# A change to a kernel

A Trainium2 kernel in raw Bass. Each change is traced through the code before it is run; then its result is given, and at the end why.

## The inputs

From the reference program:

~~~python
D_MODEL = 1024
BATCH = 1
SEQ = 256
DEPTH = 2
ATTN_HEADS = 8
ATTN_HEAD_DIM = 64
ATTN_WIDTH = ATTN_HEADS * ATTN_HEAD_DIM
IDX_HEADS = 4
IDX_HEAD_DIM = 64
MAX_TOPK = 256
Q_BLOCK = 128
HGRN_HEADS = 4
HGRN_KEY_DIM = 128
HGRN_VAL_DIM = 128
HGRN_F_WIDTH = HGRN_HEADS * HGRN_KEY_DIM
HGRN_WIDTH = HGRN_HEADS * HGRN_VAL_DIM
HGRN_CHUNK = 64
D_FF = -(-8 * D_MODEL // (3 * 256)) * 256
ROPE_THETA = 10000.0
EPS = 1e-6
IN_WIDTHS = (ATTN_WIDTH, ATTN_WIDTH, ATTN_WIDTH,
             IDX_HEADS * IDX_HEAD_DIM, IDX_HEAD_DIM, IDX_HEADS,
             HGRN_F_WIDTH, HGRN_F_WIDTH, HGRN_WIDTH, HGRN_WIDTH,
             D_MODEL, D_MODEL)
D_IN = sum(IN_WIDTHS)
DEPTH_2 = 1
D_MIX = D_MODEL
ATTN_WIDTH_2 = D_MIX // 2
HEAD_DIM = 64
N_HEADS = ATTN_WIDTH_2 // HEAD_DIM
CONV_WIDTH = D_MIX - ATTN_WIDTH_2
CONV_GROUPS = CONV_WIDTH // HEAD_DIM
CONV_K = 31
D_IN_2 = 3 * ATTN_WIDTH_2 + N_HEADS + 2 * CONV_WIDTH
D_FF_2 = int(math.ceil((8 * D_MODEL / 3) / 256) * 256)
def setup_inputs(seed=0):
    out = dict(first_inputs(seed))
    for name, value in second_inputs(seed + 1).items():
        if name != "x":
            out[name + "_2"] = value
    return out
def setup_inputs(seed=0):
    import zlib
    import numpy as np
    out = dict(_drawn_inputs(seed))
    spreads = {}
    factors = {'norm_mix': 4.07,
     'norm_ffn': 4.4,
     'q_norm': 8.0,
     'k_norm': 8.0,
     'hgrn_norm': 8.0,
     'hgrn_lower_bound': 6.234,
     'conv_b_2': 64.0,
     'conv_ln_g_2': 37.312,
     'conv_ln_b_2': 200.0,
     'mix_pre_g_2': 13.019,
     'mix_post_g_2': 34.224,
     'ffn_pre_g_2': 27.312,
     'ffn_post_g_2': 36.6,
     'ada_b_2': 4.0}
    for name, (base, spread) in spreads.items():
        noise = np.random.default_rng([zlib.crc32(name.encode()), seed]).standard_normal(out[name].shape)
        drawn = base * np.exp(spread * noise) if base else spread * noise
        out[name] = __import__('jax').numpy.asarray(drawn.astype(out[name].dtype))
    for name, factor in factors.items():
        out[name] = (out[name] * factor).astype(out[name].dtype)
    return out
~~~

## The kernel

This version passes the check below. Parts that the changes do not touch are left out, as marked.

~~~python
import math
from contextlib import ExitStack
import numpy as np
import concourse.bass as bass
from concourse import mybir
F32 = mybir.dt.float32
F32R = mybir.dt.float32r
I32 = mybir.dt.int32
U8 = mybir.dt.uint8
ALU = mybir.AluOpType
ACT = mybir.ActivationFunctionType
AX = mybir.AxisListType.X
P = 128
D = 1024
T = 256
NT = T // P
KC = D // P
DH = 64
H = 8
IH = 4
TOPK = 64
RH = 4
CH = 64
# ... lines 24 to 29 stand in the diff
TAKEN = -3e38
LEVELS = (1, 2, 4, 8, 16, 32, 64)
LEVEL_BANK = (2, 3, 1, 2, 3, 0, 1, 2)
RAW = 6
SPL = 3
UC = 256
COLS = {}
for _name, _n in (("norm_mix", 16), ("norm_ffn", 16), ("hgrn_norm", 2), ("lb", 8), ("mix_pre", 8), ("mix_post", 8),
                  ("ffn_pre", 8), ("ffn_post", 8), ("ada_b", 48), ("conv_b", 4), ("ln_g", 4), ("ln_b", 4),
                  ("c", 8), ("conv_w", 4 * CONV_K), ("b_f", 1)):
    COLS[_name] = (sum(n for _, n in COLS.values()), _n)
NPAR = sum(n for _, n in COLS.values())
# ... lines 42 to 47 left out
PADW = T + CONV_K - 1
# ... lines 49 to 77 left out
UNITS = plan_units()
# ... lines 79 to 109 left out
    count, bank, last, out, free_at = {"act": 0, "dve": 0, "gu": 0}, 0, {}, [], []
# ... lines 111 to 135 left out
def build(nc, a, out):
    base = (nc.sbuf_base + 31) // 32 * 32
    def at(name, shape, dt, off_kb):
        return nc.alloc_sbuf_tensor_at(name, shape, dt, offset=base + int(off_kb * 1024))[:]
# ... lines 140 to 145 left out
    hn = at("h_norm", [P, KC, T], F32, 120)
# ... lines 147 to 204 left out
    gu = at("gu", [P, 512], F32, 187)
    gu_h = [at(f"gu_hi{i}", [P, 2, T], F32R, 189 + 2 * i) for i in range(2)]
# ... lines 207 to 213 stand in the diff
    lfa = at("f_abs", [8, T], F32, 152)
    lfm = at("f_min", [8, T], F32, 153)
# ... lines 216 to 219 left out
    yg = at("y_gained", [P, 4, 512], F32, 136)
    gain_row = [at("mixer_gain_row", [P, D], F32, 159), at("ffn_gain_row", [P, D], F32, 163)]
    gain_dram = nc.dram_tensor("gain_rows_in_dram", (2, D), F32, kind="Internal").ap()
    xn = at("x_tm_normed", [P, 4, 512], F32, 167)
    top = [base + 199 * 1024]
    def small(name, shape, dt=F32):
# ... lines 226 to 228 left out
    par = small("params", [P, NPAR])
# ... lines 230 to 232 left out
    ones = small("ones", [P, P])
# ... lines 234 to 247 left out
    gain = small("gain2", [P, 4, KC])
# ... lines 249 to 257 left out
    def pc(name, i=0, n=1):
        o = COLS[name][0] + i
        return par[:, o:o + n]
    S = [nc.alloc_psum_tensor(f"stream{i}", [P, 512], F32)[:] for i in range(4)]
    A = [nc.alloc_psum_tensor(f"steps{i}", [P, 512], F32)[:] for i in range(4)]
    sem = nc.alloc_semaphore
    class Event:
        def __init__(self, name, n=1):
            self.sem, self.n, self.seen = sem(name), n, 0
        def at(self, b, i=0):
            return self.sem, b * self.n + i + 1
        def upto(self, b):
            return self.sem, (b + 1) * self.n
# ... lines 271 to 273 left out
        def step(self):
            self.count += 1
            self.last = (self.sem, self.count)
            return self.sem, 1
        def mark(self, event):
            event.seen += 1
            self.last = (event.sem, event.seen)
            return event.sem, 1
# ... lines 282 to 289 left out
    gains_in, par_in, masks_in, out_done = sem("gains_in"), sem("params_in"), sem("masks_in"), sem("out_done")
    ones_set, cact_set = Event("ones_set"), Event("cact_set")
# ... lines 292 to 298 stand in the diff
    x_new = Event("x_updated", 4)
    y_copied = Event("y2_copied", 4)
    x2_new = Event("x2_updated", 4)
    gains_out, gain_row_in = sem("gains_written_out"), [sem("mixer_gain_row_in"), sem("ffn_gain_row_in")]
    x_turned, x_set, o_sq2, o_rs2 = Event("x_turned", 4), Event("x_tm_set", 4), Event("out_squares", 4), Event("out_rstd", 2)
    x_scaled, x_sq2, x_ms2 = Event("x_tm_scaled_by_act", 2), Event("x_tm_squares"), Event("x_tm_mean_squares")
    p_part, x_rs, x_norm, h_turned = Event("out_part", 3), Event("x_tm_rstd"), Event("x_tm_normed_set", 2), Event("h_turned", 4)
    ada_hi, ada_lo = sem("ada_hi"), sem("ada_lo")
    ada_read = Event("modulation_read", len(ADA_GROUPS))
    evac["mod"] = ada_read.sem
    gains_set, ones_rounded = Event("gains_set"), Event("ones_rounded")
    sh_hi, sh_lo, v_sig, g_silu = (Event(n) for n in ("shift_hi", "shift_lo", "value_gate_set", "shifted_silu_set"))
    i_rot, i_t, iT_set = Event("index_rotated", 2), Event("index_transposed", 2), Event("index_T_set", 2)
    s_mm, s_relu, s_used, s_sel = (Event(n, k) for n, k in (
        ("score_products", 2), ("score_relu", 2), ("relu_used", 2), ("selected", 2)))
# ... lines 314 to 320 stand in the diff
        Event(n, k) for n, k in (
            ("keys_set", 1), ("decayed", 8),
            ("pair_products", 10), ("recurrence_out", 2), ("o_squares", 2), ("o_sum", 2), ("o_rstd", 2),
            ("yh_set", 1), ("yh_hi_set", 1), ("yh_lo_set", 1), ("pairs_taken", 5), ("blocks_copied", 3)))
    k_long, k_pack = Event("keys_decayed", 6), Event("keys_packed", 7)
    flip_set = Event("reversed_ident_set")
    r_back, r_back_set = Event("values_turned_back"), Event("values_reversed")
    r_diag, m_half = Event("diagonals_taken", 2), Event("merge_half", 2)
    g_sig, g_scaled = Event("gates_set", 2), Event("gates_scaled", 3)
    f_act, q_act, hg_act = Event("forget_set", 2), Event("hgrn_q_set", 2), Event("hgrn_gate_set", 2)
    g_mix, g_hi, g_lo = Event("mixed", 4), Event("mixed_hi", 4), Event("mixed_lo", 4)
# ... lines 332 to 338 stand in the diff
        Event(n, k) for n, k in (
            ("f_parts", 1), ("cum_set", 1), ("conv_folded", 1), ("conv_sum", 1), ("conv_mean", 1),
# ... lines 341 to 345 left out
        return next(m for m, u in enumerate(UNITS) if u[1] == b and u[2] == name and u[0] in ("tm", "tw", "fm"))
# ... lines 347 to 349 left out
        return 2048 if UNITS[m][0] in ("down", "merge", "tout") else (4 if UNITS[m][0] == "tw" else KC) * ncols(m)
    def bank(m, i=0):
# ... lines 352 to 358 stand in the diff
    sum_x, rest_x, rs_x = den[:, 0, 4:8], den[:, 1, 2:4], mx[:, 0, 0:2]
    def logit_bank(B, h):
# ... lines 361 to 371 left out
    def load_ada(sp, i):
        b, j = i // ADA_LAYER, i % ADA_LAYER
        if j == 0:
            sp.wait_ge(unit_done, UOUT[b])
            sp.wait_ge(*g_lo.at(b, 3))
        if i >= 2:
            sp.wait_ge(ada_summed, i - 1)
        sp.dma_start(ada_raw[i % 2].rearrange("p (k n) -> p k n", n=UC), block_cols(a["ada_w_2"], 0, UC * i, UC))\
            .then_inc(ada_landed[i % 2], 16)
    def load(sp, m):
        slot, done = raw[m % RAW], landed[m % RAW]
        if m >= RAW:
            sp.wait_ge(*lo_at(m - RAW))
        kind, b, name, c, w = UNITS[m]
        if kind == "merge":
            half = slot.rearrange("p (k n) -> p k n", n=UC)
            sp.dma_start(half[:, 0:4, :], block_cols(a["w_proj_attn"], b, c, w)).then_inc(done, 16)
            sp.dma_start(half[:, 4:8, :], block_cols(a["w_proj_hgrn"], b, c, w)).then_inc(done, 16)
        elif kind in ("down", "tout"):
            src = a["w_ffn_out"][b] if b < 2 else a["w_ffn_out_2"][0] if kind == "down" else a["w_o_2"][0]
            sp.dma_start(slot.rearrange("p (k n) -> p k n", n=D),
                         src.rearrange("(k p) n -> p k n", p=P)[:, 2 * name:2 * name + 2, :]).then_inc(done, 16)
        else:
            src = {"tm": "w_in", "tw": "w_in", "fm": "w_in", "out": "w_out", "gate": "w_ffn_in", "up": "w_ffn_in"}[kind]
            if b == 2:
                src = {"w_in": "w_in_2", "w_out": "w_o_2", "w_ffn_in": "w_ffn_in_2"}[src]
            ks = slice(0, KC) if kind != "tw" else slice(0, 4) if first_half(UNITS[m]) else slice(4, 8)
            sp.dma_start(slot[:, 0:held(m)].rearrange("p (k n) -> p k n", n=w),
                         block_cols(a[src], 0 if b == 2 else b, c, w)[:, ks, :]).then_inc(done, 16)
# ... lines 401 to 403 left out
    def _(sp):
# ... lines 405 to 408 left out
        sp.dma_start(con, a["consts"]).then_inc(par_in, 16)
        sp.dma_start(posi, a["positions"]).then_inc(par_in, 16)
        sp.dma_start(gqk.rearrange("p l i d -> p (l i d)"), a["gqk"]).then_inc(par_in, 16)
        for m in range(2, len(UNITS)):
            load(sp, m)
            if m == 4:
                sp.dma_start(mskf, a["masks"]).then_inc(masks_in, 16)
            if m in ADA_AFTER:
                load_ada(sp, ADA_AFTER[m])
# ... lines 418 to 424 stand in the diff
                for i in range(2):
                    sp.dma_start(gain_row[i], gain_dram[i:i + 1, :].broadcast_to([P, D]))\
                        .then_inc(gain_row_in[i], 16)
        for j in range(4):
            sp.wait_ge(*x2_new.at(1, j))
            sp.dma_start(out[P * (j // 2):P * (j // 2) + P, 512 * (j % 2):512 * (j % 2) + 512], x_tm[:, j, :])\
                .then_inc(out_done, 16)
        sp.wait_ge(out_done, 64)
    @block.tensor
    def _(pe):
# ... lines 435 to 469 left out
        def stream(count, before=None, between=None):
            for _ in range(count):
                m = cur[0]
                cur[0] += 1
                kind, b, name, _, _ = UNITS[m]
# ... lines 475 to 561 left out
        def modulation(b, g):
# ... lines 563 to 567 left out
            for n, j in enumerate(ADA_GROUPS[g]):
                pe.wait_ge(ada_lo, ADA_LAYER * b + j + 1)
                dst = S[3][:, UC * n:UC * n + UC]
# ... lines 571 to 580 stand in the diff
                mm = pe.matmul(A[0][:, 0:T], ones, hn[:, k, :], start=k == 0, stop=k == KC - 1)
            if j == 3:
                mm.then_inc(n_ms.sem, 1)
        def normed(ni, pairs=range(4)):
            return {2 * j: [n_lo.at(NTH_NORM[ni], j)] for j in pairs}
        def gained(ni, pairs=range(4)):
            return {2 * j: [x_lo.at(ni, j)] for j in pairs}
        def transposes(dst_banks, src, ev, chunks):
# ... lines 589 to 594 left out
        def attend(b, qt, free):
# ... lines 596 to 600 left out
            for n, h in enumerate(HEAD_ORDER):
# ... lines 602 to 604 left out
                o = DH * (h % 2)
                dst = logit_bank(B, h)[:, 0:n_s]
                if b == 2:
# ... lines 608 to 614 stand in the diff
            for h in range(H):
                if h % 2 == 0:
# ... lines 617 to 649 left out
            yield
        def last_chunk():
# ... lines 652 to 663 stand in the diff
            for c in range(4):
                mm = pe.transpose(A[j][:, P * c:P * c + P], xT[:, 4 * (j % 2) + c, P * (j // 2):P * (j // 2) + P],
# ... lines 666 to 676 left out
        def high_parts_first():
# ... lines 678 to 684 left out
            for j in range(4):
                pairs = [(n, k) for n in range(2) for k in (2 * j, 2 * j + 1)]
# ... lines 687 to 733 left out
        def mixer(b):
            ni = 2 * b
# ... lines 736 to 741 left out
            pe.wait_ge(*n_rs.at(ni))
# ... lines 743 to 780 left out
            second = attend(b, 1, [a_y.at(b, 0)])
# ... lines 782 to 857 left out
        second = attend(2, 1, [a_pte.at(2, 1)])
        taps = last_chunk()
# ... lines 860 to 862 left out
        next(first)
        stream(1)
# ... lines 865 to 871 stand in the diff
        next(taps)
        next(second)
        pe.wait_ge(*c_fold.at(0))
        mm = pe.matmul(conv_bank[:, T:2 * T], ones, hn2[:, 0, :], start=True, stop=True)
        mm.then_inc(c_ms.sem, 1)
        next(second)
        next(second)
        stream(1)
        pe.wait_ge(*c_fold2.at(0))
        mm = pe.matmul(conv_bank[:, 0:T], ones, scr[:, 0, :], start=True, stop=True)
# ... lines 882 to 885 left out
    def _(act):
        lane = Lane("act_lane")
        cur = [0]
        act.dma_start(par, a["params"]).then_inc(gains_in, 16)
# ... lines 890 to 892 left out
        def f(out_, in_, func, **kw):
            return act.activation(out_, in_, func, **kw)
# ... lines 895 to 902 left out
        def step():
            cur[0] += 1
# ... lines 905 to 919 left out
        def rstd(dst, src, n, ev_in, ev_out, load=True):
# ... lines 921 to 923 left out
            f(dst, src, ACT.Ln, scale=1.0 / n, bias=eps[0:dst.shape[0], :]).then_inc(*lane.step())
# ... lines 925 to 928 left out
        def shifted_in(dst, m, func, event):
            act.wait_ge(*evacuated(m))
            for c in range(2):
                ins = f(dst[:, c, :], dst[:, c, :], func, bias=sbias[:, 0, c:c + 1])
                ins.then_inc(*(lane.mark(event) if c else lane.step()))
        def gained_hi(ni, g, j):
            dst = hh if ni in (0, 2) else xg_h if ni < 4 else xs_h[:, :, 0:T]
            for k in (2 * j, 2 * j + 1):
                ins = f(dst[:, k, :], xT[:, k, :], ACT.Copy, scale=g(k))
                ins.then_inc(*(lane.mark(x_hi) if k % 2 else lane.step()))
        def square(ni, j):
            f(hn[:, 2 * j:2 * j + 2, :], xT[:, 2 * j:2 * j + 2, :], ACT.Square).then_inc(*lane.mark(n_sq))
        def normed_hi(ni):
            for j in range(4):
                act.wait_ge(*n_hn.at(NTH_NORM[ni], j))
                if ni < 4:
                    f(hh[:, 2 * j:2 * j + 2, :], hn[:, 2 * j:2 * j + 2, :], ACT.Copy).then_inc(*lane.mark(n_hi))
                else:
                    for k in (2 * j, 2 * j + 1):
                        ins = f(hh[:, k, :], hn[:, k, :], ACT.Identity, bias=mod[:, 3 * (ni - 4), k:k + 1])
                        ins.then_inc(*(lane.mark(n_hi) if k % 2 else lane.step()))
# ... lines 950 to 952 left out
        def row_factor(dst, sums, rest, t, event):
            act.wait_ge(*lane.last)
            f(rest[:, t:t + 1], sums[:, 2 * t:2 * t + 1], ACT.Identity, scale=1.0 / D, bias=eps).then_inc(*lane.step())
# ... lines 956 to 969 left out
        def mixer_out():
# ... lines 971 to 986 left out
            for j in range(4):
                if j == 2:
                    act.wait_ge(*h_turned.at(0, 2))
                    for k in (4, 5):
                        f(hn2[:, k, :], A[2][:, T * (k % 2):T * (k % 2) + T], ACT.Identity, scale=gain[:, 1, k:k + 1],
                          bias=mod[:, 3, k:k + 1]).then_inc(*lane.step())
# ... lines 993 to 1002 left out
        def attend(b, qt):
# ... lines 1004 to 1006 left out
            for h in range(H):
                scale = qsc[:, H * qt + h:H * qt + h + 1] if b < 2 else SCALE
                ins = f(pr[:, h, 0:n_s], pr[:, h, 0:n_s], ACT.Exp, scale=scale, bias=mx[:, qt, h:h + 1],
# ... lines 1010 to 1070 left out
        def wide_evac(dst, c=0):
            for t in range(NT):
                how = dict(scale=rs_t[:, t:t + 1]) if scaled_after(UNITS[here()]) else {}
                ins = f(dst[:, t, :], bank(here(), t)[:, c:c + dst.shape[2]], ACT.Copy, **how)
                ins.then_inc(*(emptied() if t == NT - 1 else lane.step()))
        def mixer(b, x_ready):
# ... lines 1077 to 1126 left out
            for qt in range(NT):
# ... lines 1128 to 1131 left out
                for i in range(2):
                    src = (A[2 + i] if qt == 0 else A[i]).rearrange("p (c t) -> p c t", c=2)
                    ins = f(rel.rearrange("p (c i) t -> p i c t", i=2)[:, i, :, 0:n_s], src[:, :, 0:n_s], ACT.Relu,
# ... lines 1135 to 1160 left out
            first, second = attend(b, 0), attend(b, 1)
# ... lines 1162 to 1186 left out
            def pack(i):
                h = 2 ** i
                for t in range(NT):
                    src, dst = (x.rearrange("p c (n two h) -> p c n two h", two=2, h=h)[:, :, :, t, :] for x in (hk[:, t], kp[i % 2]))
                    ins = f(dst, src, ACT.Copy)
# ... lines 1192 to 1240 left out
            for i in range(2):
                act.wait_ge(*r_var.at(b, i))
                f(halves[i], A[i], ACT.Ln, scale=1.0 / P, bias=eps).then_inc(*lane.step())
# ... lines 1244 to 1273 left out
        for j in range(4):
            act.wait_ge(*x_new.at(1, j))
            gained_hi(4, lambda k: gain[:, 0, k:k + 1], j)
            if j:
                square(4, j - 1)
        square(4, 3)
# ... lines 1280 to 1289 stand in the diff
        tick(2)
        act.preload_act_table_set("natural_log_exp_and_others")
        unit_in()
        z = bank(here())[0:8, 0:T]
        bf = pc("b_f")[0:8, :]
        f(lfa, z, ACT.Abs, bias=bf).then_inc(*lane.step())
# ... lines 1296 to 1298 left out
        f(lfa, lfa, ACT.Ln, bias=1.0).then_inc(*lane.mark(c_f))
# ... lines 1300 to 1305 left out
        f(qa[DH:DH + H], ident[DH:DH + H, DH:DH + H].unsqueeze(2).broadcast_to([H, H, T]), ACT.Copy).then_inc(*lane.step())
        act.wait_ge(*c_cum.at(0))
        f(ka[DH:DH + H], lfa.unsqueeze(1).broadcast_to([H, H, T]), ACT.Copy, scale=-1.0 / SCALE).then_inc(*lane.mark(c_rows))
        act.wait_ge(*n_lo.upto(NTH_NORM[4]))
        for i, dst in enumerate((qa, ka)):
            for j in range(2):
                step()
                unit_in()
                for n in range(2):
                    ins = f(dst[0:DH, 4 * j + n:4 * j + 4:2, :], b2(here())[DH * n:DH * n + DH], ACT.Copy)
                    ins.then_inc(*(emptied() if n else lane.step()))
# ... lines 1317 to 1324 left out
        first, second = attend(2, 0), attend(2, 1)
        next(first)
        for j in range(2):
            step()
            unit_in()
            f(v[:, :, UC * j:UC * j + UC], b2(here()), ACT.Copy).then_inc(*emptied())
# ... lines 1331 to 1350 stand in the diff
            f(cv[:, c, :], cv[:, c, :], ACT.Silu, bias=pc("ln_b", c)).then_inc(*lane.mark(c_act))
            act.wait_ge(*lane.last)
            f(yc_h[:, c, :], cv[:, c, :], ACT.Copy).then_inc(*lane.mark(c_hi))
# ... lines 1354 to 1361 left out
    def _(dve):
        lane = Lane("dve_lane")
        cur = [0]
        tt, ts_, stt = dve.tensor_tensor, dve.tensor_scalar, dve.scalar_tensor_tensor
# ... lines 1366 to 1375 left out
        def step():
            cur[0] += 1
# ... lines 1378 to 1380 left out
        def tick(n=1):
            for _ in range(n):
# ... lines 1383 to 1386 left out
        def unit_in(m=None):
            dve.wait_ge(unit_done, (here() if m is None else m) + 1)
# ... lines 1389 to 1397 stand in the diff
               xs_h[:, :, T:T + 2].bitcast(F32), ALU.subtract).then_inc(*lane.mark(sh_lo))
        def shifted_evac(dst, i, done):
# ... lines 1400 to 1402 left out
            for c in range(2):
                ins = dve.tensor_copy(sbias[:, i, c:c + 1], bank(here(), c)[:, T:T + 1])
                ins.then_inc(*(emptied() if c and done else lane.step()))
        def gained_lo(ni, g, j):
            hi, lo = (hh, hl) if ni in (0, 2) else (xg_h, xg_l) if ni < 4 else (xs_h[:, :, 0:T], xs_l[:, :, 0:T])
            dve.wait_ge(*x_hi.at(ni, j))
# ... lines 1409 to 1417 stand in the diff
                .then_inc(*emptied())
        def normalise(ni, g, shift=None):
            def low(j):
                dve.wait_ge(*n_hi.at(NTH_NORM[ni], j))
                if shift:
                    for k in (2 * j, 2 * j + 1):
                        ins = stt(hl[:, k, :], hn[:, k, :], shift(k), hh[:, k, :].bitcast(F32), ALU.add, ALU.subtract)
                        ins.then_inc(*(lane.mark(n_lo) if k % 2 else lane.step()))
# ... lines 1426 to 1428 left out
            dve.wait_ge(*n_rs.at(ni))
            for k in range(KC):
                ins = stt(hn[:, k, :], xT[:, k, :], g(k), rs, ALU.mult, ALU.mult)
                ins.then_inc(*(lane.mark(n_hn) if k % 2 else lane.step()))
# ... lines 1433 to 1443 left out
        def modulation(b, g):
# ... lines 1445 to 1452 left out
            tt(cols, cols, pc("ada_b", first, n), ALU.add).then_inc(*lane.mark(ada_read))
        def gains(b):
            dve.wait_ge(*lane.last)
            if b == 0:
                ts_(gain[:, 0, :], mod[:, 1, :], 1.0, None, ALU.add).then_inc(*lane.step())
                dve.wait_ge(*lane.last)
                tt(gain[:, 0, :], gain[:, 0, :], pc("mix_pre", 0, 8), ALU.mult).then_inc(*lane.mark(gains_set))
                return
            ts_(gain[:, 1, :], mod[:, 4, :], 1.0, None, ALU.add).then_inc(*lane.step())
            tt(gain[:, 2, :], mod[:, 2, :], pc("mix_post", 0, 8), ALU.mult).then_inc(*lane.step())
            tt(gain[:, 3, :], mod[:, 5, :], pc("ffn_post", 0, 8), ALU.mult).then_inc(*lane.step())
            dve.wait_ge(*lane.last)
            tt(gain[:, 1, :], gain[:, 1, :], pc("ffn_pre", 0, 8), ALU.mult).then_inc(*lane.mark(gains_set))
# ... lines 1466 to 1475 left out
        def qk(b, i, x):
            dve.wait_ge(*qk_sq.at(b, i))
            dve.tensor_reduce(qss[:, i, :], qsq.rearrange("p t (h d) -> p (t h) d", h=H), AX, ALU.add).then_inc(*lane.mark(qk_ss))
# ... lines 1479 to 1484 left out
            ts_(qsc, qsc, SCALE, None, ALU.mult).then_inc(*lane.step())
# ... lines 1486 to 1488 left out
            tt(x3, x3, qss[:, i, :].unsqueeze(2).broadcast_to([P, NT * H, DH]), ALU.mult).then_inc(*lane.mark(qk_rot))
        def select(b, qt):
# ... lines 1491 to 1494 left out
            for h in range(IH):
                w = iwh[:, qt, h:h + 1]
                if h == 0:
                    ts_(sc, rel[:, h, 0:n_s], w, None, ALU.mult).then_inc(*lane.step())
                else:
                    dve.wait_ge(*lane.last)
                    ins = stt(sc, rel[:, h, 0:n_s], w, sc, ALU.mult, ALU.add)
                    ins.then_inc(*lane.mark(s_used)) if h == IH - 1 else ins.then_inc(*lane.step())
            dve.wait_ge(*lane.last)
            stt(sc, seen, -NEG, sc, ALU.add, ALU.add).then_inc(*lane.step())
# ... lines 1505 to 1514 left out
            ts_(sel[:, qt, 0:n_s], sc, TAKEN, None, ALU.is_equal).then_inc(*lane.step())
            dve.wait_ge(*lane.last)
            stt(sel[:, qt, 0:n_s], sel[:, qt, 0:n_s], -NEG, seen, ALU.mult, ALU.add).then_inc(*lane.mark(s_sel))
            yield
        def attend(b, qt, bias):
            n_s = P * (qt + 1)
            B = A
            if qt:
                dve.wait_ge(*a_pt.at(b, 1))
# ... lines 1524 to 1531 stand in the diff
            if b < 2:
                stt(mx[:, qt, :], mx[:, qt, :], -1.0, qsc[:, H * qt:H * qt + H], ALU.mult, ALU.mult).then_inc(*lane.mark(a_mx))
            else:
                ts_(mx[:, qt, :], mx[:, qt, :], -SCALE, None, ALU.mult).then_inc(*lane.mark(a_mx))
# ... lines 1536 to 1539 left out
            dve.tensor_copy(yT[:, qt].rearrange("p c (h d) -> p (c h) d", h=2), den[:, qt, :].unsqueeze(2).broadcast_to([P, H, DH]))\
# ... lines 1541 to 1566 left out
        def longer_blocks(i):
            first, second = halves(blk[i], 1)
            tt(blk[i + 1].unsqueeze(3), first, second, ALU.mult).then_inc(*lane.step())
# ... lines 1570 to 1590 left out
        def sum_ada(i):
# ... lines 1592 to 1594 left out
            ts_(acc, w[:, 0, :], cact[:, 0:1], None, ALU.mult).then_inc(*lane.step())
            for k in range(1, KC):
                dve.wait_ge(*lane.last)
                ins = stt(acc, w[:, k, :], cact[:, k:k + 1], acc, ALU.mult, ALU.add)
                ins.then_inc(*(lane.step() if k < KC - 1 else (ada_summed, 1)))
# ... lines 1600 to 1642 left out
        def mixer(b):
# ... lines 1644 to 1685 left out
            first, second = attend(b, 0, sel[:, 0, 0:P]), attend(b, 1, sel[:, 1, :])
# ... lines 1687 to 1730 left out
            tt(flip, ident[:, ::-1], ones, ALU.mult).then_inc(*lane.mark(flip_set))
# ... lines 1732 to 1790 left out
            for j in range(4):
                step()
                unit_in()
                x = xT[:, 2 * j:2 * j + 2, :].rearrange("p c t -> p (c t)")
                tt(x, bank(here()), x, ALU.add).then_inc(*emptied())
# ... lines 1796 to 1802 stand in the diff
                shift_lo(0)
            next_gain = (lambda k: gain[:, 0, k:k + 1]) if b else (lambda k: pc("norm_mix", 8 + k))
# ... lines 1805 to 1816 left out
        def setup_lb():
# ... lines 1818 to 1836 left out
            ts_(oml, lbs, -1.0, 1.0, ALU.mult, ALU.add).then_inc(*lane.mark(lb_set))
        def setup_rope():
            two_pi, parts = 2 * math.pi, []
# ... lines 1840 to 1849 left out
            for t in range(NT):
                ts_(ang[:, t, :], inv, posf[:, t:t + 1], None, ALU.mult).then_inc(*lane.step())
            for i, (dst, turn, add) in enumerate(((sinT[:, :, 32:64], 0.0, 0.0), (cosT[:, :, 0:32], 0.25, math.pi / 2))):
                k, r = rope_w[:, 1 + 2 * i], rope_w[:, 2 + 2 * i]
                dve.wait_ge(*lane.last)
                ts_(k, ang, 1 / two_pi, turn, ALU.mult, ALU.add).then_inc(*lane.step())
                dve.wait_ge(*lane.last)
                ts_(k, k, magic, magic, ALU.add, ALU.subtract).then_inc(*lane.step())
                src = ang
                for p_ in parts:
                    dve.wait_ge(*lane.last)
                    stt(r, k, -p_, src, ALU.mult, ALU.add).then_inc(*lane.step())
                    src = r
                dve.wait_ge(*lane.last)
                ts_(r, r, add, math.pi * (1 - 1e-7), ALU.add, ALU.min).then_inc(*lane.step())
                dve.wait_ge(*lane.last)
                ins = ts_(dst, r, -math.pi * (1 - 1e-7), None, ALU.max)
                ins.then_inc(*lane.mark(rope_arg)) if i else ins.then_inc(*lane.step())
        def setup_tables():
            dve.wait_ge(*rope_trig.at(0))
            dve.tensor_copy(cosT[:, :, 32:64], cosT[:, :, 0:32]).then_inc(*lane.step())
            ts_(sinT[:, :, 0:32], sinT[:, :, 32:64], -1.0, None, ALU.mult).then_inc(*lane.step())
            dve.wait_ge(*lane.last)
        dve.memset(ones, 1.0).then_inc(*lane.mark(ones_set))
# ... lines 1874 to 1882 left out
        dve.memset(upad[:, :, 0:CONV_K - 1], 0.0).then_inc(*lane.step())
        ts_(vis, vis, -NEG, None, ALU.add).then_inc(*lane.step())
        def conv(taps, chunks):
            for j in taps:
                for c in chunks:
                    o = COLS["conv_w"][0] + CONV_K * c + j
                    w, src = par[:, o:o + 1], upad[:, c, j:j + T]
                    if j == 0:
                        ts_(cv[:, c, :], src, w, pc("conv_b", c), ALU.mult, ALU.add).then_inc(*lane.step())
                    else:
# ... lines 1893 to 1898 stand in the diff
        dve.wait_ge(*v_sig.at(0))
        for c in range(2):
            ins = stt(upad[:, c, CONV_K - 1:PADW], cv[:, 2 + c, :], sbias[:, 1, c:c + 1], sgate[:, c, :], ALU.add, ALU.mult)
            ins.then_inc(*(lane.mark(v_set) if c else lane.step()))
        dve.wait_ge(*lane.last)
        conv(range(0, 1), (0, 1))
        split_ahead()
        conv(range(1, 7), (0, 1))
# ... lines 1907 to 1910 left out
        ts_(lfm, bank(m)[0:8, 0:T], pc("b_f")[0:8, :], 0.0, ALU.add, ALU.min).then_inc(*emptied())
# ... lines 1912 to 1914 left out
        for t in range(NT):
            s = slice(P * t, P * t + P)
            dve.tensor_tensor_scan(lfa[:, s], ones[0:8, :], lfm[:, s], lfa[:, P * t - 1:P * t] if t else 0.0,
                                      ALU.mult, ALU.add).then_inc(*(lane.mark(c_cum) if t else lane.step()))
            dve.wait_ge(*lane.last)
        conv(range(7, 10), (0, 1))
        tick()
        conv(range(10, 16), (0, 1))
        tick()
        unit_in()
# ... lines 1925 to 1966 stand in the diff
        tt(scr[:, 0, :], scr[:, 0, :], scr[:, 1, :], ALU.add).then_inc(*lane.mark(c_fold2))
        split_ahead()
        dve.wait_ge(*c_rs.at(0))
        for c in range(4):
            stt(cv[:, c, :], cv[:, c, :], pc("ln_g", c), rs, ALU.mult, ALU.mult).then_inc(*lane.mark(c_aff))
        for c in range(4):
            dve.wait_ge(*c_hi.at(0, c))
            tt(yc_l[:, c, :], cv[:, c, :], yc_h[:, c, :].bitcast(F32), ALU.subtract).then_inc(*lane.mark(c_lo))
# ... lines 1975 to 1982 stand in the diff
            dve.wait_ge(*gained)
            stt(x_tm[:, j, :], yg[:, j, :], rs_t[:, j // 2:j // 2 + 1], x_tm[:, j, :], ALU.mult, ALU.add)\
# ... lines 1985 to 1988 left out
        parts = [gained_out(0, 0), gained_out(0, 1)]
# ... lines 1990 to 1997 left out
        for j in range(2):
            ts_(xn[:, j, :], x_tm[:, j, :], rs_x[:, 0:1], None, ALU.mult).then_inc(*lane.mark(x_norm))
        def affine(j):
            dve.wait_ge(*h_turned.at(0, j))
            for k in (2 * j, 2 * j + 1):
                ins = ts_(hn2[:, k, :], A[j][:, T * (k % 2):T * (k % 2) + T], gain[:, 1, k:k + 1], mod[:, 3, k:k + 1],
                          ALU.mult, ALU.add)
                ins.then_inc(*(lane.mark(n_hn) if k % 2 else lane.step()))
# ... lines 2006 to 2019 left out
        parts = [gained_out(1, j) for j in range(3)]
# ... lines 2021 to 2025 left out
def _params(i):
    def cols(x):
        return np.ascontiguousarray(x).reshape(-1, P).T
    conv = np.concatenate([np.ascontiguousarray(i["conv_w_2"][0]).T.reshape(4, P, CONV_K)[c] for c in range(4)], axis=1)
    b_f = np.zeros((P, 1), np.float32)
    b_f[0:H, 0] = i["b_f_2"][0]
    parts = [cols(i[n]) for n in ("norm_mix", "norm_ffn", "hgrn_norm", "hgrn_lower_bound", "mix_pre_g_2",
# ... lines 2033 to 2074 left out
~~~

## The check

Each version is built for the chip and then run in the instruction-level simulator with its race detector on. The run must end, and the outputs must be finite and agree with the reference within bounds. A version can fail by a data race, a semaphore race, a deadlock, NaN or inf, wrong values, a read of memory that it has not written, or a refusal by the build. The simulator fills memory that was never written with NaN and refuses most reads of bytes that still belong to an earlier tile.

## Change 1, to the kernel above

~~~diff
--- before.py
+++ after.py
@@ -24,6 +24,7 @@
 FF = 2816
 FS = FF // 256
 CONV_K = 31
+PE_TAPS = 24
 SCALE = DH ** -0.5
 EPS = 1e-6
 NEG = -1e30
@@ -207,7 +208,7 @@
     gu_l = [at(f"gu_lo{i}", [P, 2, T], F32R, 193 + 2 * i) for i in range(2)]
     upad = at("conv_in", [P, 4, PADW], F32, 183)
     cv = at("conv_acc", [P, 4, T], F32, 188)
-    diag = [at(f"conv_diagonal{j}", [P, P], F32, (194, 155, 148, 124)[j // 8] + 0.5 * (j % 8)) for j in range(CONV_K)]
+    diag = [at(f"conv_diagonal{j}", [P, P], F32, (194, 155, 148, 124)[j // 8] + 0.5 * (j % 8)) for j in range(PE_TAPS)]
     yc_h = at("conv_out_hi", [P, 4, T], F32R, 148)
     yc_l = at("conv_out_lo", [P, 4, T], F32R, 155)
     sgate = at("conv_gate", [P, 2, T], F32, 192)
@@ -292,7 +293,7 @@
     rope_arg, rope_trig, lb_exp, lb_set, lb_max = (Event(n) for n in ("rope_arg", "rope_trig", "lb_exp", "lb_set", "lb_max"))
     n_sq, n_ms, n_rs, n_hn, n_hi, n_lo = (Event(n, k) for n, k in (
         ("norm_squares", 4), ("norm_sum", 1), ("norm_rstd", 1), ("norm_out", 4), ("norm_hi", 4), ("norm_lo", 4)))
-    n_fold, p_fold = Event("norm_squares_folded", 4), Event("post_squares_folded", 4)
+    n_fold = Event("norm_squares_folded")
     p_sq, p_ms, p_rs = Event("post_squares", 4), Event("post_sum"), Event("post_rstd")
     x_hi, x_lo, n_rt, rt_set = Event("x_gained_hi", 4), Event("x_gained_lo", 4), Event("rstd_turned"), Event("rstd_of_token_set")
     sg_silu, d_part = Event("gate_silu_set", 2), Event("down_part", 3)
@@ -314,7 +315,7 @@
     qk_sq, qk_ss, qk_rs, qk_rot, qk_t, qkT_set = (Event(n, k) for n, k in (
         ("qk_squares", 2), ("qk_sums", 2), ("qk_rstd", 2), ("qk_rotated", 2), ("qk_transposed", 4), ("qkT_set", 4)))
     a_lg, a_mx, a_ex, a_rd, a_rt, a_ri, a_pt, a_pte, a_pv, a_y, a_hi, a_lo = (Event(n, k) for n, k in (
-        ("logits", 8), ("row_max_set", 2), ("probs_set", 8), ("row_sums_inverted", 2), ("inverses_turned", 2),
+        ("logits", 4), ("row_max_set", 2), ("probs_set", 8), ("row_sums_inverted", 2), ("inverses_turned", 2),
         ("inverses_set", 2), ("probs_transposed", 6),
         ("probsT_set", 6), ("attended", 2), ("y_scaled", 2), ("ya_hi_set", 2), ("ya_lo_set", 2)))
     r_k, r_m, r_lv, r_o, r_sq, r_var, r_rs, r_y, r_hi, r_lo, r_free, r_copy = (
@@ -332,7 +333,7 @@
     y_pv, y_y, y_hi, y_lo = (Event("second_" + n, 2) for n in ("attended", "y_scaled", "ya_hi_set", "ya_lo_set"))
     f_gu, f_hi, f_lo = Event("gu_set", FS), Event("gu_hi_set", FS), Event("gu_lo_set", FS)
     evac["gu"] = f_gu.sem
-    c_diag, c_tap, c_pe = Event("diagonals_set", 4), Event("last_chunk_summed"), Event("last_chunk_set")
+    c_diag, c_tap = Event("diagonals_set", 3), Event("last_chunk_summed")
     c_fold2 = Event("conv_squares_folded")
     c_rows, v_set = Event("cum_rows_set"), Event("values_set")
     c_f, c_cum, c_fold, c_ms, c_mu, c_cen, c_sq, c_var, c_rs, c_aff, c_act, c_hi, c_lo = (
@@ -352,7 +353,7 @@
         return S[BANKS[m][0][i]]
     def evacuated(m):
         return evac[evac_engine(UNITS[m])], BANKS[m][2]
-    HEAD_ORDER = (0, 2, 1, 3, 4, 6, 5, 7)
+    HEAD_ORDER = range(H)
     conv_bank = bank(UOUT[2] + 3)
     turn_bank = [bank(UOUT[2] + j) for j in range(3)]
     half_bank = [A[0], turn_bank[0]]
@@ -418,7 +419,8 @@
             if m == U0[2] + 8:
                 sp.wait_ge(*gains_set.at(1))
                 for i in range(2):
-                    sp.dma_start(gain_dram[i].rearrange("(p c) -> p c", p=P), gain[:, 2 + i, :]).then_inc(gains_out, 16)
+                    sp.dma_start(gain_dram[i].rearrange("(c p) -> p c", p=P), gain[:, 2 + i, :],
+                                 allow_slow_non_contiguous=True).then_inc(gains_out, 16)
             if m == UOUT[2] + 7:
                 sp.wait_ge(gains_out, 32)
                 sp.wait_ge(*a_pt.upto(2))
@@ -571,10 +573,9 @@
                 pe.matmul(dst, ones_r, ada_h[:, j % 4, :], start=True, stop=False)
                 pe.matmul(dst, ones_r, ada_l[:, j % 4, :], start=False, stop=True).then_inc(ada_done, 1)
         def norm_sum(ni):
-            for j in range(4):
-                pe.wait_ge(*n_fold.at(ni, j))
-                mm = pe.matmul(A[0][:, 0:T], ones, hn[:, 2 * j, :], start=j == 0, stop=j == 3)
-            mm.then_inc(n_ms.sem, 1)
+            pe.wait_ge(*n_fold.at(ni))
+            pe.matmul(A[0][:, 0:T], ones, hn[:, 0, :], start=True, stop=False)
+            pe.matmul(A[0][:, 0:T], ones, hn[:, 1, :], start=False, stop=True).then_inc(n_ms.sem, 1)
         def square_sum(ni, j):
             pe.wait_ge(*n_sq.at(ni, j))
             for k in (2 * j, 2 * j + 1):
@@ -608,7 +609,7 @@
                     mm = pe.matmul(dst, qa[0:DH + H, h, qs], ka[0:DH + H, h, 0:n_s], start=True, stop=True)
                 else:
                     mm = pe.matmul(dst, qT[o:o + DH, h // 2, qs], kT[o:o + DH, h // 2, 0:n_s], start=True, stop=True)
-                if n % 2:
+                if n % 4 == 3:
                     mm.then_inc(a_lg.sem, 1)
             yield
             n_t = 0
@@ -652,12 +653,12 @@
             for e, c in BANKS[UOUT[2] + 3][1]:
                 pe.wait_ge(evac[e], c)
             pe.wait_ge(*evacuated(unit(2, "val1")))
-            for j in range(CONV_K):
+            for j in range(PE_TAPS):
                 if j % 8 == 0:
                     if j:
                         yield
                     pe.wait_ge(*c_diag.at(0, j // 8))
-                mm = pe.matmul(conv_bank[:, 0:T], diag[j], upad[:, 3, j:j + T], start=j == 0, stop=j == CONV_K - 1)
+                mm = pe.matmul(conv_bank[:, 0:T], diag[j], upad[:, 3, j:j + T], start=j == 0, stop=j == PE_TAPS - 1)
             mm.then_inc(c_tap.sem, 1)
             yield
         def turn_x(j):
@@ -865,7 +866,6 @@
         next(second)
         pe.wait_ge(*evacuated(unit(2, "v1")))
         next(first)
-        next(taps)
         next(taps)
         next(second)
         next(taps)
@@ -1280,10 +1280,10 @@
         split_ahead()
         rstd(rs, A[0][:, 0:T], D, n_ms.at(4), n_rs)
         def diagonals(n):
-            for j in range(8 * n, min(8 * n + 8, CONV_K)):
+            for j in range(8 * n, 8 * n + 8):
                 o = COLS["conv_w"][0] + CONV_K * 3 + j
                 ins = f(diag[j], ident, ACT.Copy, scale=par[:, o:o + 1])
-                ins.then_inc(*(lane.mark(c_diag) if j in (7, 15, 23, CONV_K - 1) else lane.step()))
+                ins.then_inc(*(lane.mark(c_diag) if j % 8 == 7 else lane.step()))
         tick()
         normed_hi(4)
         shifted_in(sgate, here(), ACT.Sigmoid, v_sig)
@@ -1331,20 +1331,17 @@
             if j == 0:
                 next(first)
                 next(first)
-                diagonals(3)
             split_ahead()
         next(first)
         next(second)
-        act.wait_ge(*c_tap.at(0))
-        f(cv[:, 3, :], conv_bank[:, 0:T], ACT.Identity, bias=pc("conv_b", 3)).then_inc(*lane.mark(c_pe))
         next(second)
         act.wait_ge(*gains_set.at(1))
         act.wait_ge(*c_ms.at(0))
         f(rs, conv_bank[:, T:2 * T], ACT.Copy, scale=1.0 / 512).then_inc(*lane.mark(c_mu))
         next(second)
+        next(second)
         act.wait_ge(*c_cen.at(0))
         f(scr, cv, ACT.Square).then_inc(*lane.mark(c_sq))
-        next(second)
         rstd(rs, conv_bank[:, 0:T], 512, c_var.at(0), c_rs)
         for c in range(4):
             act.wait_ge(*c_aff.at(0, c))
@@ -1389,9 +1386,6 @@
         def emptied():
             lane.last = (evac["dve"], BANKS[here()][2])
             return evac["dve"], 1
-        def fold(j, squares, done):
-            dve.wait_ge(*squares)
-            tt(hn[:, 2 * j, :], hn[:, 2 * j, :], hn[:, 2 * j + 1, :], ALU.add).then_inc(*lane.mark(done))
         def shift_lo(i):
             dve.wait_ge(*sh_hi.at(i))
             tt(xs_l[:, :, T:T + 2], mod[:, 3 * i, :].unsqueeze(2).broadcast_to([P, KC, 2]),
@@ -1409,9 +1403,13 @@
             for k in (2 * j, 2 * j + 1):
                 ins = stt(lo[:, k, :], xT[:, k, :], g(k), hi[:, k, :].bitcast(F32), ALU.mult, ALU.subtract)
                 ins.then_inc(*(lane.mark(x_lo) if k % 2 else lane.step()))
-        def squares_folded(ni, pairs=range(4)):
-            for j in pairs:
-                fold(j, n_sq.at(ni, j), n_fold)
+        def squares_folded(ni, parts=range(2)):
+            for i in parts:
+                dve.wait_ge(*n_sq.at(ni, 2 * i + 1))
+                tt(hn[:, 4 * i:4 * i + 2, :], hn[:, 4 * i:4 * i + 2, :], hn[:, 4 * i + 2:4 * i + 4, :], ALU.add).then_inc(*lane.step())
+            if 1 in parts:
+                dve.wait_ge(*lane.last)
+                tt(hn[:, 0:2, :], hn[:, 0:2, :], hn[:, 4:6, :], ALU.add).then_inc(*lane.mark(n_fold))
         def scaled_evac(dst, by=rs):
             unit_in()
             tt(dst, bank(here()).rearrange("p (c t) -> p c t", c=2), by.unsqueeze(1).broadcast_to([P, 2, T]), ALU.mult)\
@@ -1524,8 +1522,8 @@
             for n, h in enumerate(HEAD_ORDER):
                 if (b, qt, n) == (2, 1, 4):
                     yield
-                if n % 2 == 0:
-                    dve.wait_ge(*a_lg.at(b, 4 * qt + n // 2))
+                if n % 4 == 0:
+                    dve.wait_ge(*a_lg.at(b, 2 * qt + n // 4))
                 dve.tensor_tensor_reduce(pr[:, h, 0:n_s], logit_bank(B, h)[:, 0:n_s], bias,
                                             1.0, TAKEN, ALU.add, ALU.max, mx[:, qt, h:h + 1]).then_inc(*lane.step())
             dve.wait_ge(*lane.last)
@@ -1796,7 +1794,7 @@
                 gained_lo(2 * b + 1, lambda k: pc("norm_ffn", 8 * b + k), j)
                 if j < 3:
                     split_ahead()
-                squares_folded(2 * b + 1, range(j - 1, j + j // 3) if j else ())
+                squares_folded(2 * b + 1, (j - 2,) if j >= 2 else ())
             split_ahead()
             feed_forward(b)
             if b:
@@ -1893,6 +1891,24 @@
                         dve.wait_ge(lane.sem, lane.count + 1 - len(chunks))
                         ins = stt(cv[:, c, :], src, w, cv[:, c, :], ALU.mult, ALU.add)
                         ins.then_inc(*lane.step())
+        tap_done = {}
+        def tap(c, j):
+            o = COLS["conv_w"][0] + CONV_K * c + j
+            w, src = par[:, o:o + 1], upad[:, c, j:j + T]
+            if c in tap_done:
+                dve.wait_ge(*tap_done[c])
+            if j == (PE_TAPS if c == 3 else 0):
+                ts_(cv[:, c, :], src, w, pc("conv_b", c), ALU.mult, ALU.add).then_inc(*lane.step())
+            else:
+                stt(cv[:, c, :], src, w, cv[:, c, :], ALU.mult, ALU.add).then_inc(*lane.step())
+            tap_done[c] = lane.last
+        def taps_in_turn(pairs):
+            for n in pairs:
+                tap(2, n)
+                if n < 24:
+                    tap(n % 2, 19 + n // 2)
+                else:
+                    tap(3, n)
         step()
         shifted_evac(cv[:, 2:4, :], 1, True)
         dve.wait_ge(*lane.last)
@@ -1925,42 +1941,45 @@
         dve.wait_ge(*evacuated(here() - 1))
         tt(upad[:, 2:4, CONV_K - 1:PADW], bank(here()).rearrange("p (c t) -> p c t", c=2), sgate, ALU.mult)\
             .then_inc(*emptied())
-        conv(range(16, 20), (0, 1))
+        conv(range(16, 19), (0, 1))
+        dve.wait_ge(*lane.last)
+        taps_in_turn(range(0, 1))
         tick()
-        conv(range(20, 24), (0, 1))
+        taps_in_turn(range(1, 5))
         tick()
-        conv(range(24, 28), (0, 1))
+        taps_in_turn(range(5, 9))
         tick()
         first, second = (attend(2, qt, vis[:, T - P * (qt + 1):T]) for qt in range(NT))
         next(first)
-        conv(range(28, CONV_K), (0, 1))
-        conv(range(0, 4), (2,))
+        taps_in_turn(range(9, 14))
         next(first)
-        conv(range(4, 18), (2,))
+        taps_in_turn(range(14, 22))
         next(second)
         next(first)
-        conv(range(18, 22), (2,))
+        taps_in_turn(range(22, 24))
         next(first)
-        conv(range(22, 26), (2,))
+        taps_in_turn(range(24, 27))
         next(second)
-        conv(range(26, CONV_K), (2,))
+        taps_in_turn(range(27, CONV_K))
         step()
         split_ahead()
         dve.wait_ge(*lane.last)
         tt(hn2[:, 0, :], cv[:, 0, :], cv[:, 1, :], ALU.add).then_inc(*lane.step())
         dve.wait_ge(*lane.last)
         tt(hn2[:, 0, :], hn2[:, 0, :], cv[:, 2, :], ALU.add).then_inc(*lane.step())
+        dve.wait_ge(*c_tap.at(0))
+        tt(cv[:, 3, :], conv_bank[:, 0:T], cv[:, 3, :], ALU.add).then_inc(*lane.step())
         dve.wait_ge(*lane.last)
-        dve.wait_ge(*c_pe.at(0))
         tt(hn2[:, 0, :], hn2[:, 0, :], cv[:, 3, :], ALU.add).then_inc(*lane.mark(c_fold))
         next(second)
         step()
         split_ahead()
         step()
+        next(second)
+        next(second)
         dve.wait_ge(*c_mu.at(0))
         tt(cv, cv, rs.unsqueeze(1).broadcast_to([P, 4, T]), ALU.subtract).then_inc(*lane.mark(c_cen))
-        for _ in range(3):
-            next(second)
+        next(second)
         dve.wait_ge(*c_sq.at(0))
         tt(scr[:, 0:2, :], scr[:, 0:2, :], scr[:, 2:4, :], ALU.add).then_inc(*lane.step())
         dve.wait_ge(*lane.last)
@@ -1975,8 +1994,7 @@
         def gained_out(i, j):
             dve.wait_ge(gain_row_in[i], 16)
             dve.wait_ge(*o_sq2.at(i, j))
-            row = gain_row[i].rearrange("p (q c) -> p c q", c=KC)[:, 4 * (j % 2):4 * (j % 2) + 4, :]
-            tt(yg[:, j, :].rearrange("p (c q) -> p c q", c=4), A[j].rearrange("p (c q) -> p c q", c=4), row, ALU.mult).then_inc(*lane.step())
+            tt(yg[:, j, :], A[j], gain_row[i][:, 512 * (j % 2):512 * (j % 2) + 512], ALU.mult).then_inc(*lane.step())
             return lane.last
         def finished(i, j, gained):
             dve.wait_ge(*o_rs2.at(i, j // 2))
~~~

### Trace

**Step 1. The hunks in order.**
- `PE_TAPS = 24`; `diag` shrinks from 31 tiles to 24, dropping those at 124 KB.
- `n_fold` becomes one mark per norm; `p_fold` and `fold` go.
- `a_lg` goes from 8 to 4 per layer; `c_pe` goes; `c_diag` goes from 4 to 3.
- `HEAD_ORDER` becomes `range(H)`.
- The gain store uses `(c p) -> p c`; `gained_out` reads `gain_row` unpermuted.
- `norm_sum` is two matmuls on A[0]; `squares_folded` is a tree.
- The logits signal comes every four heads; `last_chunk` has 24 taps; one `next(taps)` goes.
- ACT: `diagonals(3)` and the `c_pe` copy go; one `next(second)` moves before the `c_cen` wait.
- DVE: `tap` and `taps_in_turn` are new; `conv_bank` is added on DVE; two `next(second)` move before the `c_mu` wait.

**Step 2. Diagonals and PE taps.** ACT fills `range(8*n, 8*n+8)` and marks at j = 7, 15, 23, so `c_diag` reaches 3. PE waits on `c_diag.at(0, 0)`, `.at(0, 1)`, `.at(0, 2)`, for values 1, 2, 3. The generator yields at j=8, at j=16 and after `c_tap`: three yields. By old line numbers, 868, 869, 871 and 872 held `next(taps)`; with 868 gone, three remain. The third call runs j = 16..23, where `stop` is set at 23 and `c_tap` rises. Counts agree.

**Step 3. Does every convolution tap occur once?** Chunks 0 and 1 get `conv` ranges 0, 1–6, 7–9, 10–15, 16–18. Then `tap(n % 2, 19 + n // 2)` for n = 0..23: n=0 gives (0,19), n=1 gives (1,19), n=12 gives (0,25), n=23 gives (1,30). Chunk 2 gets n = 0..30, and the calls 0, 1–4, 5–8, 9–13, 14–21, 22–23, 24–26, 27–30 leave no gap. Chunk 3 gets 24..30 on DVE and 0..23 on PE. Its bias enters once, at `j == (PE_TAPS if c == 3 else 0)`, where `ts_` overwrites the old contents of `cv[:, 3, :]`. All 31 taps are present in each chunk.

**Step 4. Are the in-place accumulations ordered?** `tap` waits on `tap_done[c]`, which is the lane semaphore at that chunk's last step. For first use of chunks 0 and 1, `dve.wait_ge(*lane.last)` after `conv(range(16, 19), ...)` covers tap 18.

Harder question: `tap(2, 0)` reads `upad[:, 2, 0:256]`, where the writer of the columns from `CONV_K - 1` on signals `emptied()`, not the lane semaphore. That writer precedes the six `conv` instructions on DVE, and the wait is for the last of them. The Trainium skill calls the VectorE queue strict FIFO, but says a same-engine read-after-write needs a semaphore or an intervening operation. Here a semaphore wait on a later DVE instruction stands between. The code elsewhere rests on the same completion order: `normalise` marks `n_hn` only at odd k, and ACT then reads both chunks. The suspicion closes on that intervening completion wait.

**Step 5. Combining chunk 3.** After `step()`, `split_ahead()` and `dve.wait_ge(*lane.last)`, tap (3,30) is complete. Then `dve.wait_ge(*c_tap.at(0))` precedes `tt(cv[:, 3, :], conv_bank[:, 0:T], cv[:, 3, :], ...)`: one PSUM input, one SBUF input, fp32 output to SBUF, legal. PE next writes `conv_bank` for `c_ms` only after `c_fold`, and `c_fold` follows `dve.wait_ge(*lane.last)` on that add. So no bank collision there. ACT writes `yc_h` over diag[16..23] only after `c_aff`, which follows the `c_tap` wait through DVE; the removed `c_pe` wait is not missed.

**Step 6. Does DVE waiting on `c_tap` hang?** PE raises it in the third `next(taps)`, before its third `next(second)` and before its `c_fold` wait. DVE has by then run `next(second)` twice, which covers all of `second`'s logits. Formerly DVE waited for ACT, which itself waited for `c_tap`, so the new chain is shorter.

**Step 7. The moved `next(second)` calls.** DVE: c_fold, #3, #4, #5, wait `c_mu`, mark `c_cen`, #6. ACT: wait `c_ms`, mark `c_mu`, #3, #4, wait `c_cen`. PE: wait `c_fold`, mark `c_ms`, two stages, `stream(1)`, wait `c_fold2`. Could DVE #4 or #5 need something held behind `c_mu`? ACT does not wait for `c_cen` until after its #4, and PE runs its two stages once `c_fold` is set. If ACT #4 needs DVE #6, DVE gets there, since `c_mu` was marked before ACT #3. The stage bodies are left out; no cycle appears in the printed waits. `rs` and `scr` keep their order through `c_mu`, `c_cen` and `c_sq`.

**Step 8. Logits.** PE increments at n = 3 and 7: per layer, qt 0 gives 1, 2 and qt 1 gives 3, 4. DVE waits `a_lg.at(b, 2*qt + n//4)`, the same values. For (2,1) DVE yields at n=4, after the third only. The first four heads remain {0,1,2,3}, so a half keeps its banks.

Can adjacent heads at row offsets 0 and 64 write one bank? The Trainium skill forbids different row tiles on one bank at once. `logit_bank` is left out. The old order signalled after heads 0 and 2 and let DVE read while PE wrote heads 1 and 3; if 0 and 1 had shared a bank, that passing version would have collided PE with DVE. So heads 0,2 and 1,3 are in separate banks, and the new neighbours 0 and 1 write different ones. DVE now waits for both banks of a half, a stricter condition.

**Step 9. Norm folding.** Part 0 waits for `n_sq.at(ni, 1)` and adds chunks 2:4 into 0:2; part 1 waits for `.at(ni, 3)` and adds 6:8 into 4:6. After a lane wait, 4:6 goes into 0:2 and marks `n_fold`. In `mixer`, j=2 calls part 0 and j=3 part 1; the lane count covers both. PE sums chunks 0 and 1, the even and odd sums. `n_fold.at(ni)` needs ni+1, one mark per norm. Other callers of `squares_folded` are left out.

**Step 10. Gain rows.** DRAM index is now c·128+p, the model index itself, so the broadcast row is in natural order. The slice `512*(j%2)` matches `out`'s column split. Descriptors become 4-byte runs, 1024 over 16 engines, far below 65,535. The wait on `gains_out` at 32 remains.

**Step 11. Weighing.** No fault follows from the printed lines. The riskiest new access is `tap(2, 0)` reading `upad`, closed by `dve.wait_ge(*lane.last)` after `conv(range(16, 19), (0, 1))`. Next is the head order, closed by inference about the banks. Residual risk lies in the unseen attend stages and unseen callers. The forecast is a pass.

Verdict before the run: it passes the check (chance of passing: 80 in 100).

### Result

The version passed the check. It also gave the right result on a Trainium2 chip.

## Why change 1 passed

A near version failed with a data race:

~~~text
PsumBankConflict: PSUM bank conflict (core 0): DVE READ(steps0) and the earlier PE WRITE(steps0) both use PSUM bank 4, partitions 0-31, and nothing orders them: the earlier instruction is PE instruction #325 and engine DVE is only synchronized with PE instructions through #324.
Prior Instruction I-990 :  PE Matmult out=[dt.float32@steps0_set+256:[[512, 128], [1, 128]]] in=[dt.float32@kT_84_set+256:[[1024, 64], [1, 128]], dt.float32@qT_83_set+256:[[1024, 64], [1, 128]]] start_tensor_calc=True stop_tensor_calc=True tile_size=(64, 128) tile_position=(0, 0) 
[cut]
~~~

From that version to this one:

~~~diff
--- before.py
+++ after.py
@@ -316,5 +316,5 @@
         ("qk_squares", 2), ("qk_sums", 2), ("qk_rstd", 2), ("qk_rotated", 2), ("qk_transposed", 4), ("qkT_set", 4)))
     a_lg, a_mx, a_ex, a_rd, a_rt, a_ri, a_pt, a_pte, a_pv, a_y, a_hi, a_lo = (Event(n, k) for n, k in (
-        ("logits", 8), ("row_max_set", 2), ("probs_set", 8), ("row_sums_inverted", 2), ("inverses_turned", 2),
+        ("logits", 4), ("row_max_set", 2), ("probs_set", 8), ("row_sums_inverted", 2), ("inverses_turned", 2),
         ("inverses_set", 2), ("probs_transposed", 6),
         ("probsT_set", 6), ("attended", 2), ("y_scaled", 2), ("ya_hi_set", 2), ("ya_lo_set", 2)))
@@ -610,5 +610,5 @@
                 else:
                     mm = pe.matmul(dst, qT[o:o + DH, h // 2, qs], kT[o:o + DH, h // 2, 0:n_s], start=True, stop=True)
-                if n % 2:
+                if n % 4 == 3:
                     mm.then_inc(a_lg.sem, 1)
             yield
@@ -1523,6 +1523,6 @@
                 if (b, qt, n) == (2, 1, 4):
                     yield
-                if n % 2 == 0:
-                    dve.wait_ge(*a_lg.at(b, 4 * qt + n // 2))
+                if n % 4 == 0:
+                    dve.wait_ge(*a_lg.at(b, 2 * qt + n // 4))
                 dve.tensor_tensor_reduce(pr[:, h, 0:n_s], logit_bank(B, h)[:, 0:n_s], bias,
                                             1.0, TAKEN, ALU.add, ALU.max, mx[:, qt, h:h + 1]).then_inc(*lane.step())
~~~

The riskiest spot is the natural head order. In the near version `if n % 2:` signals after heads 0 and 1, and DVE waits on `a_lg.at(b, 4 * qt + n // 2)`. Its message names the PE write: I-990 writes `steps0_set+256`, reads `kT_84_set+256` at `tile_position=(0, 0)`. With 256 columns per `h // 2` and row offset 0, that is head 2, in bank `steps0`. The DVE read is of `steps0` too. The first two-head signal releases only heads 0 and 1, and step 8 sets head 1's bank apart from head 2's, so by elimination the read is of head 0; its signal covers PE only through #324 while the write is #325. So heads 0 and 2 share a bank, and a two-head signal lets PE write beside DVE's read.

This version signals at `if n % 4 == 3:`, waits on `a_lg.at(b, 2 * qt + n // 4)` and sizes the event at 4: values 1 and 2 for qt 0, 3 and 4 for qt 1 in layer 0. DVE reads heads 0 to 3 only after all four are written. Before the change `(0, 2, 1, 3, 4, 6, 5, 7)` protected the finer signal, since the two heads of one bank were both written before their signal.

The rule is the PSUM skill page's: two engines must not use one bank and quadrant at once, disjoint columns included; the message enforces it.

The trace in hindsight. The forecast was right. Step 8 decided it: it recounted the signal (1, 2, then 3, 4) and inferred from the old order that heads 0 and 2 cannot share a bank with heads 1 and 3. The near message confirms the part it touches, placing head 2 in `steps0`; it does not print the bank of heads 1 and 3. Step 8 called the new wait "a stricter condition" without saying that the natural order needs it, which the near run shows. Steps 7, 8 and 9 leaned on left-out lines: the attend stages, `logit_bank` and other callers of `squares_folded`. The pass settles those for the simulator, and the reported chip run gave the right result.

To carry over. When the issue order of matmuls changes while the consumer's signal stays finer than a bank group, list which outputs share a PSUM bank and check that each signal comes after the last write to every bank the consumer then reads.
